# A change to a kernel

A Trainium2 kernel in raw Bass. Each change is traced through the code before it is run; then its result is given, and at the end why.

## The inputs

From the reference program:

~~~python
D_MODEL = 1024
BATCH = 1
SEQ = 512
DEPTH = 1
HEAD_DIM = 64
MIX_WIDTH = D_MODEL
NSA_WIDTH = MIX_WIDTH // 2
DSA_WIDTH = MIX_WIDTH - NSA_WIDTH
NSA_HEADS = NSA_WIDTH // HEAD_DIM
NSA_KV_HEADS = 2
NSA_KV_W = NSA_KV_HEADS * HEAD_DIM
DSA_HEADS = DSA_WIDTH // HEAD_DIM
DSA_KV_HEADS = 2
DSA_KV_W = DSA_KV_HEADS * HEAD_DIM
IDX_HEADS = 4
IDX_DIM = 64
CMP_BLOCK = 32
CMP_STRIDE = 16
CMP_HIDDEN = 256
SEL_BLOCK = 64
SEL_TOPN = 16
WINDOW = 512
DSA_TOPK_MAX = 256
ROPE_THETA = 10000.0
EPS = 1e-6
Q_BLOCK = 128
SEL_Q_BLOCK = 64
NEG = -1e30
FORCE = 1e6
ATTN_SCALE = HEAD_DIM ** -0.5
IN_WIDTHS = (NSA_WIDTH, NSA_KV_W, NSA_KV_W, NSA_KV_W, NSA_KV_W, NSA_KV_W, NSA_KV_W,
             3 * NSA_HEADS, NSA_WIDTH,
             DSA_WIDTH, DSA_KV_W, DSA_KV_W, IDX_HEADS * IDX_DIM, IDX_DIM, IDX_HEADS, DSA_WIDTH)
IN_COLS = sum(IN_WIDTHS)
DEPTH_2 = 2
LRU_WIDTH = D_MODEL
LRU_BLOCKS = 8
LRU_BLOCK_W = LRU_WIDTH // LRU_BLOCKS
CONV_W = 4
LRU_C = 8.0
MLA_HEADS = 8
def setup_inputs(seed=0):
    out = dict(first_inputs(seed))
    for name, value in second_inputs(seed + 1).items():
        if name != "x":
            out[name + "_2"] = value
    return out
def setup_inputs(seed=0):
    import zlib
    import numpy as np
    out = dict(_drawn_inputs(seed))
    spreads = {}
    factors = {'norm_gain': 8.0,
     'nsa_q_gain': 8.0,
     'nsa_kc_gain': 31.504,
     'nsa_ks_gain': 8.0,
     'nsa_kw_gain': 8.0,
     'cmp_pe_k': 8.0,
     'cmp_k_b1': 29.639,
     'cmp_pe_v': 12.041,
     'cmp_v_b1': 64.0,
     'dsa_q_gain': 8.0,
     'dsa_k_gain': 8.0,
     'conv_b_2': 200.0,
     'lru_ba_2': 200.0,
     'lru_bx_2': 200.0,
     'q_norm_g_2': 64.0,
     'kv_norm_g_2': 64.0,
     'final_norm_g_2': 143.72,
     'b_ada_2': 7.228,
     'conv_w_2': 7.153,
     'lru_wa_2': 64.0,
     'lru_wx_2': 22.332,
     'lru_a_param_2': 64.0,
     'w_ffn_in_2': 8.0,
     'w_ffn_out_2': 8.0}
    for name, (base, spread) in spreads.items():
        noise = np.random.default_rng([zlib.crc32(name.encode()), seed]).standard_normal(out[name].shape)
        drawn = base * np.exp(spread * noise) if base else spread * noise
        out[name] = __import__('jax').numpy.asarray(drawn.astype(out[name].dtype))
    for name, factor in factors.items():
        out[name] = (out[name] * factor).astype(out[name].dtype)
    return out
~~~

## The kernel

This version passes the check below. Parts that the changes do not touch are left out, as marked.

~~~python
import math
from contextlib import ExitStack
import numpy as np
import concourse.bass as bass
from concourse import mybir
ALU = mybir.AluOpType
ACT = mybir.ActivationFunctionType
F32 = mybir.dt.float32
F32R = mybir.dt.float32r
BF16 = mybir.dt.bfloat16
I32 = mybir.dt.int32
AX_X = mybir.AxisListType.X
P = 128
D = 1024
KD = D // P
S = 512
NT = S // P
HEADS = 8
DH = 64
HALF = DH // 2
NCMP = 32
CMP_STRIDE, CMP_BLOCK, CMP_HID = 16, 32, 256
TOPK = 128
QK = 192
Q_RANK, KV_RANK = 256, 128
DFF = 2816
FT = DFF // P
FH = FT // 2
LAYERS = 2
LRU_C = 8.0
NEG = -1e30
TAKEN = -3.0e38
EPS = 1e-6
THETA = 10000.0
RAW_RING = 7
SPLIT_RING = 4
ADA = 48
def stream_order():
    order = []
    ada = [("ada", 0, i) for i in range(ADA)]
    for g in P1_ORDER:
        for s in range(4):
# ... lines 43 to 49 stand in the diff
    for layer in range(LAYERS):
        if layer + 1 < LAYERS:
            ada += [("ada", layer + 1, i) for i in range(ADA)]
        order += [("kvq", layer, s) for s in range(4)]
        for q in range(4):
            order += [("xl", layer, 2 * q), ("xl", layer, 2 * q + 1)]
            order += [("ga", layer, n) for n in GA_BESIDE[q]] + [("lg", layer, q)]
        order += [("ga", layer, n) for n in range(5, KD)]
        order += [("gb", layer, n) for n in range(KD)]
        order += [("uqr", layer), ("uv", layer)]
        order += [("hd", layer, n) for n in range(4)]
        if layer == 0:
            order += [ada.pop(0) for _ in MLA_ADA]
        for n in range(KD):
            order.append(("o2", layer, n))
            if layer == 0:
                order += [ada.pop(0) for _ in range((0, 1, 2, 2, 2, 1, 0, 0)[n])]
        for half in range(2):
            for f in range(half * FH, half * FH + FH):
                for kind in ("fg", "fu"):
                    order.append((kind, layer, f))
                    if ada:
                        order.append(ada.pop(0))
            for s in range(FH):
                order.append(("fo", layer, half, s))
                if ada:
# ... lines 76 to 82 stand in the diff
GA_BESIDE = ((0, 1), (2,), (3,), (4,))
P1_ORDER = (0, 1, 4, 2, 3, 5, 6)
STREAM = stream_order()
SLOT = {key: n for n, key in enumerate(STREAM)}
WEIGHTS = [key for key in STREAM if key[0] not in ("ada", "cw")]
WSLOT = {key: n for n, key in enumerate(WEIGHTS)}
assert len(STREAM) % RAW_RING == 0
def fo_slot(layer, half, n):
    return ("fo", layer, half, (n * FH + FH - 1) // 8)
def in_attention(key):
    return key[:2] == ("ada", 0) and key[2] // 8 in (0, MLA_CB)
def vector_splits(key):
    return key[0] == "gb" or (key[0] == "ga" and key[2] >= 5)
def next_norm(layer):
    return f"m{layer + 1}" if layer + 1 < LAYERS else "fin"
def mod_points():
    anchors = [("o1", n) for n in range(KD)] + [("o2", 0, n) for n in range(KD)]
    for half in range(2):
        anchors += [("fu", 0, f) for f in range(half * FH, half * FH + FH)]
        anchors += [fo_slot(0, half, n) for n in range(KD)]
    anchors = list(dict.fromkeys(anchors))
    out = {}
# ... lines 105 to 112 stand in the diff
    return out
MODS = mod_points()
PB_ADA, PCONV_W, PCONV_B, PBA, PBX, PA, PQG, PKVG, PCOLS = 0, 48, 80, 88, 96, 104, 112, 114, 115
G_Q, G_KC, G_KS, G_KW, G_QD, G_KD, G_ONE, G_ROWS = 0, 1, 2, 3, 4, 5, 6, 7
SEMAPHORES = (
    "step", "consts", "x_in0", "x_in1", "x_in2", "x_in3", "x_in4", "w0_in", "w0_lo", "gain_in", "passed", "normed", "stored", "ada", "w_hi", "square", "sq_added", "n1_added", "norm_consts", "head_sq", "head_sq_read", "ada_scaled", "ada_sum", "pool_set",
    "read_act", "full", "ca", "read_dve", "gmix", "h_hi", "lru_par", "lru_w", "topk", "iscore", "cos_sin",
    "cmp_shift", "cmp_exp", "nmax", "mix_hi", "x_new", "conv", "xc_hi", "tanh", "lru_a", "one_aa", "mult",
    "ya_gated", "c_hi", "y_full", "y_hi", "hid", "hid_hi", "x_half", "h_lo", "yb", "y_lo", "cmp_p", "xc_lo",
    "p_norm", "hid_lo", "w_used", "gated_in",
)
UNITS1 = [(b, j, g, qt) for b in (0, 1) for j in range(4) for qt in range(NT) for g in range(2)]
UNITS1 += [(2, j, g, qt) for qt in range(NT) for j in range(4) for g in range(2)]
O1_SPLITS = (75, 80, 88)
CMP_START = (32, 40, 48, 56)
CMP_MASK, CMP_EXP, CMP_NORM, CMP_TURN, CMP_MOVE, CMP_PV, CMP_ADD = 0, 1, 2, 4, 4, 6, 6
TOPK_UNITS = tuple(range(2, 50, 3))
assert len(TOPK_UNITS) == TOPK // 8
HEAD_GROUPS = {1: 384, 2: 512, 3: 512}
def head_square(g, tt):
    return NT * list(HEAD_GROUPS).index(g) + tt
def cmp_tile(u, step):
    return CMP_START.index(u - step) if u - step in CMP_START else None
T_LAG, O_LAG = 3, 4
RING = 4
def evictor(v):
    return "read_dve" if v % 4 == 3 else "read_act"
UNITS2 = [(h, qt) for h in range(HEADS) for qt in range(NT)]
def program(nc, a, known):
    note = {}
    with ExitStack() as ctx:
        base = (nc.sbuf_base + 63) // 64 * 64
        KB = 1024
        def at(name, shape, dt, off):
            return nc.alloc_sbuf_tensor_at(name, shape, dt, offset=base + int(off))
        X = at("X", [P, KD, S], F32, 0)
        HH = at("HH", [P, KD, S], F32R, 16 * KB)
        HL = at("HL", [P, KD, S], F32R, 32 * KB)
        RAW = [at(f"RAW{i}", [P, 1024], F32, (48 + 4 * i) * KB) for i in range(RAW_RING)]
        split0 = 48 + 4 * RAW_RING
        WH = [at(f"WH{i}", [P, 1024], F32R, (split0 + 8 * i) * KB) for i in range(SPLIT_RING)]
# ... lines 154 to 163 left out
        vec1 = small("vec1", [P, 3 * KD], F32)
# ... lines 165 to 215 left out
        MIX = w("MIX", [P, NT, D], F32, 8)
# ... lines 217 to 244 left out
        CQH = at("CQH", [P, 2, S], F32R, 25 * KB)
        CKH = at("CKH", [P, S], F32R, 29 * KB)
# ... lines 247 to 257 left out
        landed = [ctx.enter_context(nc.semaphore(f"slot_landed{i}")) for i in range(RAW_RING)]
        sem = {name: ctx.enter_context(nc.semaphore(name)) for name in SEMAPHORES}
        step = sem["step"]
        count = dict.fromkeys(SEMAPHORES, 0)
        def mark(name, *key, by=1):
            count[name] += by
            note[(name,) + key] = count[name]
            return by
        def value(*key):
            if known and key not in known:
                raise KeyError(key)
            return known.get(key, 1)
# ... lines 270 to 272 left out
        def ring(key):
            return SLOT[key] % RAW_RING
        def loads(key):
            return 16 * (SLOT[key] // RAW_RING + 1)
# ... lines 277 to 279 left out
        def raw(key):
            return RAW[SLOT[key] % RAW_RING]
# ... lines 282 to 289 left out
        def accumulator(layer, cb):
            return ACC3[:] if (layer, cb) == (0, MLA_CB) else ACC[:, cb % 2, :]
# ... lines 292 to 295 left out
        def _(sp):
            def load(dst, src):
                sp.dma_start(dst, src).then_inc(sem["consts"], mark("consts", by=16))
            sp.dma_start(RAW[0][:, 0:512], a["stream"][0][:, 0:512]).then_inc(sem["w0_in"], mark("w0_in", by=16))
            sp.dma_start(RAW[0][:, 512:1024], a["stream"][0][:, 512:1024]).then_inc(landed[0], 16)
            for s in range(1, 4):
                sp.dma_start(RAW[s][:], a["stream"][s]).then_inc(landed[s], 16)
            for dst, name in ((ones, "ones"), (ident, "ident")):
                sp.dma_start(dst[:], a[name]).then_inc(sem["norm_consts"], mark("norm_consts", by=16))
# ... lines 305 to 318 left out
            for s in range(4, RAW_RING):
                sp.dma_start(RAW[s][:], a["stream"][s]).then_inc(landed[s], 16)
            with sp.Fori(1, len(STREAM) // RAW_RING) as i:
                for s in range(RAW_RING):
                    sp.wait_ge(sem["passed"], i * RAW_RING + (s + 1 - RAW_RING))
                    sp.dma_start(RAW[s][:], a["stream"][bass.ds(i * RAW_RING + s, 1)].rearrange(
                        "o p c -> (o p) c")).then_inc(landed[s], 16)
# ... lines 326 to 330 left out
        def _(pool):
            at_slot = [0]
            by_vector = [None]
            def pass_through(key, ahead=SPLIT_RING - 1):
                pass_to(SLOT[WEIGHTS[min(WSLOT[key] + ahead, len(WEIGHTS) - 1)]] + 1)
            def pass_to(end):
                while at_slot[0] < end:
                    k = STREAM[at_slot[0]]
                    if in_attention(k):
                        pool.wait_ge(sem["ada_scaled"], value("ada_scaled", k[2]))
                        if k[2] % 8:
                            add_ada(k)
                    elif k[0] == "ada":
                        pool.wait_ge(sem["ada"], value("ada", *k[1:]))
                    elif k[0] == "cw":
                        pool.wait_ge(*last_use(k))
                    elif vector_splits(k):
                        mark("passed", *k)
                        at_slot[0] += 1
                        by_vector[0] = k
                        continue
                    else:
                        if by_vector[0]:
                            pool.wait_ge(sem["passed"], value("passed", *by_vector[0]))
                            by_vector[0] = None
                        pool.wait_ge(sem["w_hi"], value("w_hi", *k))
                        nc.gpsimd.tensor_tensor(lo(k)[:], raw(k)[:], hi(k)[:].bitcast(F32),
                                                ALU.subtract).then_inc(sem["passed"], mark("passed", *k))
                        at_slot[0] += 1
                        continue
                    pool.wait_ge(sem["passed"], max(1, count["passed"]))
                    pool.sem_inc(sem["passed"], 1)
                    count["passed"] += 1
                    at_slot[0] += 1
            def add_ada(k):
                i = k[2]
                acc = accumulator(0, i // 8)
                pool.wait_ge(sem["pool_set"], max(1, count["pool_set"]))
                nc.gpsimd.tensor_tensor(acc, acc, raw(k)[:], ALU.add).then_inc(sem["ada_sum"], mark("ada_sum", i))
                pool.wait_ge(sem["ada_sum"], value("ada_sum", i))
            def add_squares(tag, sq, total, key_of=None):
                for k in range(1, KD - 1):
                    if key_of:
                        pass_through(key_of(k))
                    pool.wait_ge(sem["square"], value("square", tag, k))
                    if k > 1:
                        pool.wait_ge(sem["sq_added"], value("sq_added", tag, k - 1))
                    nc.gpsimd.tensor_tensor(total[:], sq[:, 0, :] if k == 1 else total[:],
                                            sq[:, k % 2, :], ALU.add).then_inc(
                        sem["sq_added"], mark("sq_added", tag, k))
                if key_of:
                    pass_through(key_of(KD - 1))
            nc.gpsimd.memset(TKM[:], 0.0).then_inc(sem["pool_set"], mark("pool_set", "tkm"))
            nc.gpsimd.memset(VBLK[:], 0.0).then_inc(sem["pool_set"], mark("pool_set", 0))
            nc.gpsimd.memset(KC2[:], 0.0).then_inc(sem["pool_set"], mark("pool_set", 1))
            for s in range(4):
                mark("passed", *STREAM[s])
            at_slot[0] = 4
            pool.wait_ge(sem["passed"], value("passed", *STREAM[3]))
            for kv in range(2):
                pass_through(("p1", (4, 2)[kv], 3))
                pool.wait_ge(sem["consts"], value("consts", "all"))
                pool.wait_ge(sem["read_act"], value("read_act", "tc", kv))
                if kv:
                    pool.wait_ge(sem["full"], value("full", "hid", 0))
                for i in range(2):
                    src = KC2[:, :, 16 * i:16 * i + 16 * NCMP].rearrange(
                        "p g (c b t) -> p b g c t", b=8, t=2)[:, :, :, :, 0]
                    nc.gpsimd.tensor_tensor(
                        CA[:, 8 * i:8 * i + 8, :].rearrange("p b (g c) -> p b g c", g=2), src,
# ... lines 401 to 407 stand in the diff
                nc.gpsimd.memset(KT[0:DH, 2 * i + 1, :], 0.0).then_inc(sem["pool_set"], mark("pool_set", 2 + i))
            pass_through(("o1", 0), 0)
            for qt in range(NT):
                pool.wait_ge(sem["read_dve"], value("read_dve", "o", 1, UNITS1.index((2, 3, 1, qt))))
                pool.wait_ge(sem["read_act"], value("read_act", "p1", 6, qt))
                nc.gpsimd.tensor_tensor(MIX[:, qt, :], MIX[:, qt, :], Z[:, qt, :], ALU.mult).then_inc(
                    sem["gmix"], mark("gmix", qt))
            add_squares("m0", SQT, SQ2, lambda k: ("o1", k))
            for layer in range(LAYERS):
                pass_through(("gb", layer, KD - 1))
                pool.wait_ge(sem["ya_gated"], value("ya_gated", layer, KD - 1))
                pool.wait_ge(sem["passed"], max(1, count["passed"]))
                nc.gpsimd.memset(KPE[DH:P, 0, :], 0.0)
                nc.gpsimd.memset(KPE[0:DH, 1, :], 0.0).then_inc(sem["pool_set"], mark("pool_set", "kpe", layer))
                pool.wait_ge(sem["pool_set"], value("pool_set", "kpe", layer))
                pass_through(("hd", layer, 3))
                add_squares(f"f{layer}", SQT, SQ2, lambda k: ("o2", layer, k))
                add_squares(next_norm(layer), SQT, SQ2, lambda k: fo_slot(layer, 1, k))
        @block.scalar
        def _(act):
            split_next = [0]
            def split_through(key, ahead=SPLIT_RING - 1):
                last = min(WSLOT[key] + ahead, len(WEIGHTS) - 1)
                while split_next[0] <= last:
                    k = WEIGHTS[split_next[0]]
                    act.wait_ge(landed[ring(k)], loads(k))
                    if split_next[0] >= SPLIT_RING:
                        act.wait_ge(*last_use(WEIGHTS[split_next[0] - SPLIT_RING]))
                    nc.scalar.activation(hi(k)[:], raw(k)[:], ACT.Copy).then_inc(sem["w_hi"], mark("w_hi", *k))
                    split_next[0] += 1
            def evict(dst, *key, func=ACT.Copy, **kw):
                act.wait_ge(sem["full"], value("full", *key))
                b = bank_of(*key)
                n = int(np.prod(dst.shape[1:]))
                return nc.scalar.activation(dst, b[0:dst.shape[0], 0:n], func, **kw).then_inc(
                    sem["read_act"], mark("read_act", *key))
            def square(tag, k, sq):
                if tag == "n1":
                    if k >= 4:
                        act.wait_ge(sem["n1_added"], value("n1_added", tag, max(1, k - 4)))
                    dst = first_square(k)
                else:
                    if k >= 2:
                        act.wait_ge(sem["sq_added"], value("sq_added", tag, max(1, k - 2)))
                    dst = sq[:, k % 2, :]
                nc.scalar.activation(dst, X[:, k, :], ACT.Square, scale=float(D) ** -0.5).then_inc(
                    sem["square"], mark("square", tag, k))
            def norm_hi(tag, tmp, shift):
                for k in range(KD):
                    act.wait_ge(sem["normed"], value("normed", tag, k))
                    ins = nc.scalar.activation(HH[:, k, :], tmp[:, k % 2, :], ACT.Identity, bias=shift[:, k:k + 1])
                    ins.then_inc(sem["h_hi"], mark("h_hi", tag, k))
            nc.scalar.dma_start(vec1[:], a["vec1"]).then_inc(sem["gain_in"], mark("gain_in", by=16))
# ... lines 461 to 466 left out
            nc.scalar.activation(TKM[:], TKM[:], ACT.Identity)
            act.wait_ge(sem["gain_in"], value("gain_in"))
            def scaled_input(k):
                nc.scalar.activation(HH[:, k, :], X[:, k, :], ACT.Identity, scale=vec1[:, k:k + 1]).then_inc(
                    sem["h_hi"], mark("h_hi", "n1", k))
            first = ("p1", 0, 0)
# ... lines 473 to 475 left out
            nc.scalar.activation(hi(first)[:, 0:512], raw(first)[:, 0:512], ACT.Copy).then_inc(
# ... lines 477 to 479 left out
            act.wait_ge(landed[0], loads(first))
            nc.scalar.activation(hi(first)[:, 512:1024], raw(first)[:, 512:1024], ACT.Copy).then_inc(
                sem["w_hi"], mark("w_hi", *first))
            split_next[0] = 1
            for s in range(1, 4):
# ... lines 485 to 487 left out
                split_through(("p1", 0, s), 0)
            for k in range(KD):
                square("n1", k, None)
            split_through(("p1", 1, 0), 0)
# ... lines 492 to 495 left out
            nc.scalar.activation(lt[:, 1], lt[:, 0], ACT.Exp, scale=-1.0).then_inc(
                sem["lru_par"], mark("lru_par", 1))
            split_through(("p1", 1, 3), 0)
            def evict_group(g):
                split_through(("p1", g, 3), 0 if g in (2, 3, 6) else SPLIT_RING - 1)
                if g == 0:
                    act.wait_ge(step, value("rstd", "n1"))
                for tt in range(NT):
                    act.wait_ge(sem["full"], value("full", "p1", g, tt))
                    b = bank_of("p1", g, tt)
                    rstd = stat[:, 1, tt:tt + 1]
                    if g == 0:
                        nc.scalar.activation(MISC[:, tt, :], b[:, 0:384], ACT.Identity, scale=rstd)
                        nc.scalar.activation(gate[:, tt, 24:28], b[:, 408:412], ACT.Identity,
                                             scale=stat[:, 2, tt:tt + 1])
                        nc.scalar.activation(gate[:, tt, 0:24], b[:, 384:408], ACT.Sigmoid, scale=rstd).then_inc(
                            sem["read_act"], mark("read_act", "p1", g, tt))
                    elif g < 5:
                        if g in HEAD_GROUPS:
                            i = head_square(g, tt)
                            if i >= 4:
                                act.wait_ge(sem["head_sq_read"], value("head_sq_read", i - 4))
                            n = HEAD_GROUPS[g]
                            nc.scalar.activation(HSQ[:, i % 4, 0:n], b[:, 0:n], ACT.Square, scale=rstd).then_inc(
                                sem["head_sq"], mark("head_sq", i))
                        evict(G[g][:, tt, :], "p1", g, tt, func=ACT.Identity, scale=rstd)
                    else:
                        act.wait_ge(sem["iscore"], value("iscore", 3, 3))
                        evict(Z[:, tt, (g - 5) * 512:(g - 4) * 512], "p1", g, tt, func=ACT.Silu, scale=rstd)
            def relus(qt):
                n = (qt + 1) * P
                for h in range(1, 4):
                    if qt > 1:
                        act.wait_ge(sem["iscore"], value("iscore", qt - 1, h))
                    evict(RELU[:, h - 1, 0:n], "idx", qt, h, func=ACT.Relu)
            def shift_in(kv):
                act.wait_ge(sem["full"], value("full", "tc", kv))
                b = bank_of("tc", kv)
                act.wait_ge(sem["pool_set"], value("pool_set", 1))
                if kv:
                    act.wait_ge(sem["ca"], value("ca", 0, 1))
                for g in range(2):
# ... lines 538 to 543 stand in the diff
            evict_group(1)
            for i in range(3):
                evict(QIT[:, i, :] if i < 2 else KIT[:], "ti", i)
            evict_group(4)
            relus(1)
            shift_in(0)
            evict_group(2)
            relus(2)
            relus(3)
            split_through(("p1", 3, 0))
            evict(HID[0:2 * NCMP, 0, :], "hid", 0, func=ACT.Silu)
            shift_in(1)
            evict_group(3)
            split_through(("p1", 5, 1), 0)
            evict(HID[0:2 * NCMP, 1, :], "hid", 1, func=ACT.Silu)
            for kv in range(2):
                evict(HIDT[:, kv].rearrange("p c t -> p (c t)"), "ht", kv)
            evict(CK[0:2 * NCMP, 0, :], "co", 0)
            act.wait_ge(sem["full"], value("full", "co", 1))
            b = bank_of("co", 1)
            act.wait_ge(sem["pool_set"], value("pool_set", 0))
            for g in range(2):
                for r in range(4):
                    last = nc.scalar.activation(VBLK[32 * r:32 * r + 32, g, DH * r:DH * r + DH],
# ... lines 568 to 573 stand in the diff
                b = bank_of("tk", i)
                nc.scalar.activation(KT[0:DH, 2 * i, :], b[0:DH, :], ACT.Copy)
                nc.scalar.activation(KT[DH:P, 2 * i + 1, :], b[DH:P, :], ACT.Copy).then_inc(
                    sem["read_act"], mark("read_act", "tk", i))
            for i in range(4):
                evict(QNT[:, i, :], "tqn", i)
            act.wait_ge(sem["full"], value("full", "tkc"))
            b = bank_of("tkc")
            nc.scalar.activation(KCT[0:DH, :], b[0:DH, 0:NCMP], ACT.Copy)
            nc.scalar.activation(KCT[DH:P, :], b[0:DH, NCMP:2 * NCMP], ACT.Copy).then_inc(
# ... lines 584 to 603 stand in the diff
                v = u - T_LAG
                if v >= 0 and evictor(v) == "read_act":
                    if v >= RING:
                        act.wait_ge(sem["full"], value("full", "o", 1, v - RING))
                    evict(PT1[:, v % RING, 0:(UNITS1[v][3] + 1) * P], "t", 1, v)
                if u < len(UNITS1):
                    n = (UNITS1[u][3] + 1) * P
                    act.wait_ge(sem["nmax"], value("nmax", 1, u))
                    if u >= RING:
                        act.wait_ge(sem["full"], value("full", "t", 1, u - RING))
                    act.wait_ge(sem["full"], value("full", "s", 1, u))
                    b = bank_of("s", 1, u)
                    nc.scalar.activation(PR[:, u % RING, 0:n], b[:, 0:n], ACT.Exp, bias=nmax[:, u % 8:u % 8 + 1],
                                         accum_out=rsum[:, u % 8:u % 8 + 1]).then_inc(
                        sem["read_act"], mark("read_act", "s", 1, u))
                qt = cmp_tile(u, CMP_EXP)
                if qt is not None:
                    act.wait_ge(sem["cmp_shift"], value("cmp_shift", qt))
                    nc.scalar.activation(PC[:, qt % 2], PC[:, qt % 2], ACT.Exp).then_inc(
                        sem["cmp_exp"], mark("cmp_exp", qt))
                qt = cmp_tile(u, CMP_MOVE)
                if qt is not None:
# ... lines 626 to 633 stand in the diff
                nc.scalar.activation(HH[:, i, :], b[:], ACT.Copy).then_inc(sem["mix_hi"], mark("mix_hi", i))
            for n in range(KD):
                split_through(("o1", n))
                act.wait_ge(sem["x_new"], value("x_new", "m0", n))
                square("m0", n, SQT)
            for layer in range(LAYERS):
                L = layer
                def vec(col):
                    return par[:, L, col:col + 1]
                split_through(("kvq", L, 0), 0)
                norm_hi(f"m{L}", NTMP, mod[:, L, 0:KD])
                split_through(("kvq", L, 3))
                for tt in range(NT):
                    evict(KVR[:, tt, :], "kvq", L, tt)
                def decays(ns):
                    for n in ns:
                        act.wait_ge(sem["tanh"], value("tanh", L, n))
                        nc.scalar.activation(LR[:, n, :], LR[:, n, :], ACT.Exp, scale=csc[:, L, n:n + 1]).then_inc(
                            sem["lru_a"], mark("lru_a", L, n))
                def roots(ns):
                    for n in ns:
                        act.wait_ge(sem["one_aa"], value("one_aa", L, n))
                        nc.scalar.activation(YA[:, n, :], YA[:, n, :], ACT.Sqrt, scale=-1.0).then_inc(
                            sem["mult"], mark("mult", L, n))
                for q in range(4):
                    split_through(("xl", L, 2 * q))
                    for n in (2 * q, 2 * q + 1):
                        split_through(("xl", L, n))
                        act.wait_ge(sem["conv"], value("conv", L, n))
                        if n >= 2:
                            act.wait_ge(sem["full"], value("full", "li", L, n - 2))
                        nc.scalar.activation(XCH[:, n % 2, :], XC[:, n, :], ACT.Copy).then_inc(
                            sem["xc_hi"], mark("xc_hi", L, n))
                    for n in GA_BESIDE[q]:
                        split_through(("ga", L, n))
                        evict(SG[:, n, :], "ga", L, n, func=ACT.Sigmoid)
                    split_through(("lg", L, q))
                    for n in (2 * q, 2 * q + 1):
                        evict(LR[:, n, :], "lr", L, n, func=ACT.Sigmoid, bias=vec(PBA + n))
                        if n >= 4:
                            act.wait_ge(sem["gated_in"], value("gated_in", L, n - 4))
                        evict(LI[:, n % 4, :], "li", L, n, func=ACT.Sigmoid, bias=vec(PBX + n))
                        act.wait_ge(sem["read_act"], value("read_act", "lr", L, n))
                        nc.scalar.activation(YA[:, n, :], LR[:, n, :], ACT.Tanh, scale=csc[:, L, n:n + 1]).then_inc(
# ... lines 678 to 683 left out
                for n in range(5, KD):
                    split_through(("ga", L, n))
                    evict(SG[:, n, :], "ga", L, n, func=ACT.Sigmoid)
                roots(range(4, KD))
                for n in range(KD):
                    split_through(("gb", L, n))
                    act.wait_ge(sem["ya_gated"], value("ya_gated", L, n))
                    evict(SG[:, n, :], "gb", L, n, func=ACT.Sigmoid)
                for i in range(3):
                    act.wait_ge(sem["full"], value("full", "tc2", L, i))
                    b = bank_of("tc2", L, i)
                    dst = CQH[:, i, :] if i < 2 else CKH[:]
                    nc.scalar.activation(dst, b[:], ACT.Identity, scale=vec(PQG + i)).then_inc(
# ... lines 697 to 702 left out
                split_through(("uqr", L))
                for tt in range(NT):
                    evict(QRR[:, tt, :], "qr", L, tt, scale=float(QK) ** -0.5)
                split_through(("uv", L))
# ... lines 707 to 709 left out
                for h in range(2):
                    evict(QN[:, h, :], "qn", L, h, scale=float(QK) ** -0.5)
                for i in range(4):
                    evict(QRT[:, i, :], "tq", L, i)
                for u in range(len(UNITS2) + O_LAG):
# ... lines 715 to 743 left out
                    if u < len(UNITS2):
                        h, qt = UNITS2[u]
                        if L == 0 and u in MLA_ADA:
                            scale_ada(8 * MLA_CB + MLA_ADA.index(u))
                        if L == 0 and u in MLA_O2:
                            split_through(("o2", L, MLA_O2.index(u)), 0)
                        if qt == 1 and 1 <= h < HEADS - 1:
                            split_through(("hd", L, 3) if h > 1 and L == 0 else ("hd", L, (h + 1) // 2),
                                          0 if L == 0 and h > 1 else SPLIT_RING - 1 - (L == 0))
                            act.wait_ge(sem["full"], value("full", "s", 2 + L, 4 * (h - 1) + 3))
                            evict(QN[:, (h + 1) % 2, :], "qn", L, h + 1, scale=float(QK) ** -0.5)
                for n in range(KD):
                    split_through(("o2", L, n))
# ... lines 757 to 759 left out
                for half in range(2):
                    for f in range(half * FH, half * FH + FH):
                        split_through(("fg", L, f))
# ... lines 763 to 765 left out
                        split_through(("fu", L, f))
# ... lines 767 to 769 left out
                    for n in range(KD):
                        split_through(fo_slot(L, half, n))
# ... lines 772 to 778 left out
        def _(dve):
            V = nc.vector
            ada_next = [0]
            ada_list = [k for k in STREAM if k[0] == "ada" and not in_attention(k)]
            def ada_through(key, behind=1):
                while ada_next[0] < len(ada_list) and SLOT[ada_list[ada_next[0]]] <= SLOT[key] + behind:
                    ada_one()
            def ada_one():
                k = ada_list[ada_next[0]]
                _, layer, i = k
                cb, r = divmod(i, 8)
                acc = accumulator(layer, cb)
                c = vec1[:, 2 * KD + r:2 * KD + r + 1]
                dve.wait_ge(landed[ring(k)], loads(k))
                if r == 0:
                    if cb >= 2 and (layer, cb) != (0, MLA_CB + 2):
                        dve.wait_ge(sem["full"], value("full", "mod", layer, cb - 2, 1))
                    elif cb < 2 and layer:
                        dve.wait_ge(sem["full"], value("full", "mod", layer - 1, ADA // 8 - 2 + cb, 1))
                    ins = V.tensor_scalar(acc, raw(k)[:], c, None, ALU.mult)
                else:
                    dve.wait_ge(sem["ada"], value("ada", layer, i - 1))
                    ins = V.scalar_tensor_tensor(out=acc, in0=raw(k)[:], scalar=c, in1=acc, op0=ALU.mult,
                                                 op1=ALU.add)
                ins.then_inc(sem["ada"], mark("ada", layer, i))
                ada_next[0] += 1
            def mods(key):
                for layer, cb in MODS.get(key, ()):
                    cols = mod[:, layer, 8 * cb:8 * cb + 8]
                    for h in range(2):
                        dve.wait_ge(sem["full"], value("full", "mod", layer, cb, h))
                        b = bank_of("mod", layer, cb, h)
                        V.tensor_reduce(cols[:, 4 * h:4 * h + 4], b[:].rearrange("p (c k) -> p c k", c=4), AX_X,
                                        ALU.add).then_inc(sem["read_dve"], mark("read_dve", "mod", layer, cb, h))
                    dve.wait_ge(sem["read_dve"], value("read_dve", "mod", layer, cb, 1))
                    V.tensor_tensor(cols, cols, par[:, layer, PB_ADA + 8 * cb:PB_ADA + 8 * cb + 8],
                                    ALU.add).then_inc(step, 1)
                    dve.wait_ge(step, own())
                    if cb in (1, 4):
                        V.tensor_scalar(sc1[:, layer, cb // 4, :], cols, 1.0, None, ALU.add).then_inc(step, 1)
# ... lines 819 to 861 left out
            def norm(tag, tmp, gain, shift):
# ... lines 863 to 871 left out
                for k in range(KD + 1):
                    if k < KD:
                        dst = tmp(k)
                        if k >= 2 and tag != "fin":
                            dve.wait_ge(sem["h_lo"], value("h_lo", tag, k - 2))
                        ins = V.scalar_tensor_tensor(out=dst, in0=X[:, k, :], scalar=gain[:, k:k + 1], in1=b[:],
# ... lines 878 to 885 left out
            def tables(tab, cs, row, scale, parts=P):
                nt = cs.shape[2]
                g = [spread(gains[0:parts, row, HALF * i:HALF * i + HALF], "p (o d) -> p o d", [parts, nt, HALF])
                     for i in range(2)]
                for out, src, s, gi in ((tab[:, 0, :, 0:HALF], 0, scale, 0), (tab[:, 0, :, HALF:DH], 0, scale, 1),
                                        (tab[:, 1, :, 0:HALF], 1, -scale, 1), (tab[:, 1, :, HALF:DH], 1, scale, 0)):
# ... lines 892 to 910 left out
            def tmp4(i, x4, buf=None):
                _, A, B, _ = x4.shape
# ... lines 913 to 919 left out
            def head_sums(g, tt, out):
                i = head_square(g, tt)
# ... lines 922 to 925 left out
                V.tensor_reduce(out, src, AX_X, ALU.add).then_inc(sem["head_sq_read"], mark("head_sq_read", i))
                dve.wait_ge(sem["head_sq_read"], value("head_sq_read", i))
# ... lines 928 to 951 left out
            def first_lows(k):
                dve.wait_ge(sem["h_hi"], value("h_hi", "n1", k))
                V.scalar_tensor_tensor(out=HL[:, k, :], in0=X[:, k, :], scalar=vec1[:, k:k + 1],
                                       in1=HH[:, k, :].bitcast(F32), op0=ALU.mult, op1=ALU.subtract).then_inc(
                    sem["h_lo"], mark("h_lo", "n1", k))
            slot = ("p1", 0, 0)
            first_lows(0)
            dve.wait_ge(sem["w_hi"], value("w_hi", *slot, 0))
            V.tensor_tensor(lo(slot)[:, 0:512], raw(slot)[:, 0:512], hi(slot)[:, 0:512].bitcast(F32),
# ... lines 961 to 963 left out
            V.tensor_tensor(lo(slot)[:, 512:1024], raw(slot)[:, 512:1024], hi(slot)[:, 512:1024].bitcast(F32),
                            ALU.subtract).then_inc(sem["passed"], 1)
            for s in range(1, 4):
                first_lows(2 * s)
                first_lows(2 * s + 1)
                slot = ("p1", 0, s)
                dve.wait_ge(sem["w_hi"], value("w_hi", *slot))
                dve.wait_ge(sem["passed"], value("passed", "p1", 0, s - 1))
                V.tensor_tensor(lo(slot)[:], raw(slot)[:], hi(slot)[:].bitcast(F32), ALU.subtract).then_inc(
# ... lines 973 to 1021 left out
            for t in range(0, NT, 2):
                dve.wait_ge(sem["read_act"], value("read_act", "p1", 0, t + 1))
# ... lines 1024 to 1061 left out
            def rope_keys():
# ... lines 1063 to 1065 left out
                dve.wait_ge(sem["read_act"], value("read_act", "p1", 1, 3))
                for i, row in enumerate((G_KS, G_KW, G_KD)):
                    x4 = G[1][:, :, i * P:(i + 1) * P].rearrange("p a (b d) -> p a b d", d=DH)
                    tables(TAB, CS1, row, 1.0)
# ... lines 1070 to 1073 left out
            def rope_queries(g, row):
                tables(TAB, CS1, row, DH ** -0.5)
# ... lines 1076 to 1079 left out
                for t in range(NT):
                    dve.wait_ge(sem["read_act"], value("read_act", "p1", g, t))
# ... lines 1082 to 1106 left out
            def take_topk(qt):
                for _ in range(TOPK // 8):
# ... lines 1109 to 1153 left out
            for u in range(nU + O_LAG):
# ... lines 1155 to 1170 left out
                if v >= 0 and v % 2:
                    br, j, _, qt = UNITS1[v]
# ... lines 1173 to 1180 left out
                    for g in range(2):
# ... lines 1182 to 1186 left out
                        if br == 1:
                            dst = MIX[:, qt, head * DH:(head + 1) * DH]
                            V.scalar_tensor_tensor(out=dst, in0=b[:, 0:DH], scalar=cc, in1=dst, op0=ALU.mult,
                                                   op1=ALU.add).then_inc(
                                sem["read_dve"], mark("read_dve", "o", 1, unit))
                        else:
                            first = (8 + head if br else head) * DH
                            dst = MIX[:, qt, first:first + DH]
                            V.tensor_scalar(dst, b[:, 0:DH], cc, None, ALU.mult).then_inc(
                                sem["read_dve"], mark("read_dve", "o", 1, unit))
                mods(("att", u))
# ... lines 1198 to 1254 left out
            for layer in range(LAYERS):
# ... lines 1256 to 1302 left out
                def gate_in(n):
                    dve.wait_ge(sem["read_act"], value("read_act", "li", L, n))
                    V.tensor_tensor(XC[:, n, :], XC[:, n, :], LI[:, n % 4, :], ALU.mult).then_inc(
                        sem["gated_in"], mark("gated_in", L, n))
                def split_low(kind, n):
                    slot = (kind, L, n)
                    dve.wait_ge(sem["w_hi"], value("w_hi", *slot))
                    dve.wait_ge(sem["passed"], value("passed", *STREAM[SLOT[slot] - 1]))
                    V.tensor_tensor(lo(slot)[:], raw(slot)[:], hi(slot)[:].bitcast(F32), ALU.subtract).then_inc(
# ... lines 1312 to 1319 left out
                def recur(n):
# ... lines 1321 to 1324 left out
                    dve.wait_ge(sem["gated_in"], value("gated_in", L, n))
# ... lines 1326 to 1452 left out
            norm("fin", lambda k: YA[:, k, :], vec1[:, KD:2 * KD], None)
        @block.tensor
        def _(pe):
# ... lines 1456 to 1494 left out
            def dense_pair(keys, tag):
# ... lines 1496 to 1498 left out
                for k in range(KD):
# ... lines 1500 to 1506 left out
                    for i, key in enumerate(keys):
                        w_hi, _ = wpair(key, k * P, P)
# ... lines 1509 to 1512 left out
            def dense(key, chunks, x):
# ... lines 1514 to 1519 left out
                for slot in dict.fromkeys(s for s, _ in chunks):
# ... lines 1521 to 1531 left out
            def tokens(kind, slots, width, tag):
                b = []
                for s, slot in enumerate(slots):
                    halves = slot == ("p1", 0, 0)
                    order = [(tt, c) for tt in range(NT) for c in range(2)]
                    if halves:
                        order = [(tt, c) for c in range(2) for tt in range(NT)]
# ... lines 1539 to 1541 left out
                    for tt, c in order:
# ... lines 1543 to 1590 left out
            def warm(tag, i, n):
                if tag != "fin":
                    b = claim("warm", tag, i)
                    for _ in range(n):
                        nc.tensor.matmul(b[:], identb[:], keep[:], start=True, stop=True)
            def mods(key):
                for layer, cb in MODS.get(key, ()):
                    if in_attention(("ada", layer, 8 * cb + 7)):
                        pe.wait_ge(sem["ada_sum"], value("ada_sum", 8 * cb + 7))
                    else:
                        pe.wait_ge(sem["ada"], value("ada", layer, 8 * cb + 7))
                    acc = accumulator(layer, cb)
                    for h in range(2):
                        turn(("mod", layer, cb, h), [acc[:, (4 * h + c) * P:(4 * h + c + 1) * P] for c in range(4)])
            def project(g):
                tokens(("p1", g), [("p1", g, s) for s in range(4)], 412 if g == 0 else 512, "n1")
            def index(qt):
                n = (qt + 1) * P
                for h in range(4):
                    pe.wait_ge(sem["read_act"], value("read_act", "ti", 2))
                    b = claim("idx", qt, h)
                    r = slice(DH * (h % 2), DH * (h % 2) + DH)
                    full(nc.tensor.matmul(b[:, 0:n], QIT[r, h // 2, qt * P:(qt + 1) * P], KIT[r, 0:n],
                                          start=True, stop=True), "idx", qt, h)
            def hidden(kv):
# ... lines 1616 to 1618 left out
                for i in range(16):
                    slot = ("cw", kv, i // 4)
                    pe.wait_ge(landed[ring(slot)], loads(slot))
                    last = nc.tensor.matmul(b[0:2 * NCMP, 0:CMP_HID], CA[:, i, :],
                                            raw(slot)[:, (i % 4) * CMP_HID:(i % 4 + 1) * CMP_HID],
# ... lines 1624 to 1636 left out
            index(1)
            pe.wait_ge(sem["read_act"], value("read_act", "p1", 1, 3))
            turn(("tc", 0), [G[1][:, tt, 384:512] for tt in range(NT)])
            project(2)
            index(2)
            index(3)
            hidden(0)
            pe.wait_ge(sem["read_act"], value("read_act", "p1", 4, 3))
# ... lines 1645 to 1680 left out
            for u in range(nU + O_LAG):
                mods(("att", u))
# ... lines 1683 to 1887 left out
def lay_out(v):
    A = {k: np.asarray(x) for k, x in v.items()}
# ... lines 1890 to 1912 left out
    for g, cols in groups.items():
        for s, x in enumerate(rows(w[:, cols])):
            slots[("p1", g, s)] = x
# ... lines 1916 to 1920 left out
    for L in range(LAYERS):
# ... lines 1922 to 1948 left out
        ada = A["w_ada_2"][L].reshape(KD, P, 6, 1024)
        for cb in range(6):
            for k in range(KD):
                slots[("ada", L, 8 * cb + k)] = ada[k, :, cb]
# ... lines 1953 to 1960 left out
    vec1 = np.concatenate([col(A["norm_gain"][0]), col(A["final_norm_g_2"]), col(A["c_2"][0])], 1)
# ... lines 1962 to 1976 left out
    return {
        "xt": A["x"][0].T.reshape(KD, P, S).transpose(1, 0, 2), "stream": stream, "ones": np.ones((P, P), f),
        "ident": np.eye(P, dtype=f), "causal": np.where(i[None, :] <= i[:, None], 0.0, NEG).astype(f),
        "vec1": vec1, "par": par, "freq": freq[None], "pos": A["positions_2"],
# ... lines 1981 to 1983 left out
def kernel(**inputs):
# ... lines 1985 to 1988 left out
    for _ in range(2):
# ... lines 1990 to 1997 left out
~~~

## The check

Each version is built for the chip and then run in the instruction-level simulator with its race detector on. The run must end, and the outputs must be finite and agree with the reference within bounds. A version can fail by a data race, a semaphore race, a deadlock, NaN or inf, wrong values, a read of memory that it has not written, or a refusal by the build. The simulator fills memory that was never written with NaN and refuses most reads of bytes that still belong to an earlier tile.

## Change 1, to the kernel above

~~~diff
--- before.py
+++ after.py
@@ -43,7 +43,7 @@
             order.append(("p1", g, s))
             if (g, s) in ((2, 3), (5, 1)):
                 order += [("cw", g // 5, i) for i in range(4)]
-    order += [ada.pop(0) for _ in ATT_ADA]
+    order += [ada.pop(0) for _ in range(8)]
     for n in range(KD):
         order.append(("o1", n))
         order += [ada.pop(0) for _ in range((2, 3, 3, 3, 3, 2, 0, 0)[n])]
@@ -76,7 +76,7 @@
                     order.append(ada.pop(0))
         assert not ada
     return order
-ATT_ADA = tuple(range(4, 76, 9))
+MODS_ATT = 8
 MLA_ADA = (7, 9, 12, 15, 17, 20, 22, 24)
 MLA_O2 = (26, 28, 30)
 MLA_CB = 3
@@ -105,8 +105,8 @@
     for layer in range(LAYERS):
         for cb in range(ADA // 8):
             last = 8 * cb + 7
-            if layer == 0 and last < len(ATT_ADA):
-                key = ("att", ATT_ADA[last] + 4)
+            if layer == 0 and cb == 0:
+                key = ("att", MODS_ATT)
             else:
                 key = next(k for k in anchors if SLOT[k] > SLOT[("ada", layer, last)] + (k[0] not in ("o1", "o2")))
             out.setdefault(key, []).append((layer, cb))
@@ -401,7 +401,7 @@
                         pe2[:, kv, 8 * i:8 * i + 8].rearrange("p (b o q) -> p b o q", o=1, q=1).broadcast_to(
                             [P, 8, 2, NCMP]),
                         ALU.add).then_inc(sem["ca"], mark("ca", kv, i))
-            pass_through(("p1", 6, 3), 0)
+            pass_to(SLOT[("ada", 0, 7)] + 1)
             pool.wait_ge(sem["full"], value("full", "p1", 6, NT - 1))
             for i in range(3):
                 nc.gpsimd.memset(KT[DH:P, 2 * i, :], 0.0)
@@ -538,6 +538,20 @@
                     nc.scalar.activation(KC2[0:DH, g, 0:S], b[g * DH:(g + 1) * DH, :], ACT.Copy)
                     last = nc.scalar.activation(KC2[DH:P, g, 0:S - 1], b[g * DH:(g + 1) * DH, 1:S], ACT.Copy)
                 last.then_inc(sem["read_act"], mark("read_act", "tc", kv))
+            def scale_ada(i):
+                k = ("ada", 0, i)
+                cb, row = divmod(i, 8)
+                act.wait_ge(landed[ring(k)], loads(k))
+                if row:
+                    dst = raw(k)[:]
+                else:
+                    dst = accumulator(0, cb)
+                    if cb:
+                        act.wait_ge(sem["gated_in"], value("gated_in", 0, KD - 1))
+                    else:
+                        act.wait_ge(sem["head_sq_read"], value("head_sq_read", head_square(3, NT - 1)))
+                nc.scalar.activation(dst, raw(k)[:], ACT.Identity, scale=vec1[:, 2 * KD + row:2 * KD + row + 1]).then_inc(
+                    sem["ada_scaled"], mark("ada_scaled", i))
             evict_group(0)
             act.wait_ge(sem["lru_w"], value("lru_w"))
             nc.scalar.activation(lt[:, 3], lt[:, 2], ACT.Ln).then_inc(sem["lru_par"], mark("lru_par", 2))
@@ -568,6 +582,8 @@
                                                 b[32 * g:32 * g + 32, 0:DH], ACT.Copy)
             last.then_inc(sem["read_act"], mark("read_act", "co", 1))
             evict_group(5)
+            for i in range(8):
+                scale_ada(i)
             evict_group(6)
             for i in range(3):
                 act.wait_ge(sem["full"], value("full", "tk", i))
@@ -584,20 +600,6 @@
                 sem["read_act"], mark("read_act", "tkc"))
             act.wait_ge(step, value("angles"))
             nc.scalar.activation(cs2[:], cs2[:], ACT.Sin).then_inc(sem["cos_sin"], mark("cos_sin"))
-            def scale_ada(i):
-                k = ("ada", 0, i)
-                cb, row = divmod(i, 8)
-                act.wait_ge(landed[ring(k)], loads(k))
-                if row:
-                    dst = raw(k)[:]
-                else:
-                    dst = accumulator(0, cb)
-                    if cb:
-                        act.wait_ge(sem["gated_in"], value("gated_in", 0, KD - 1))
-                    else:
-                        act.wait_ge(sem["head_sq_read"], value("head_sq_read", head_square(3, NT - 1)))
-                nc.scalar.activation(dst, raw(k)[:], ACT.Identity, scale=vec1[:, 2 * KD + row:2 * KD + row + 1]).then_inc(
-                    sem["ada_scaled"], mark("ada_scaled", i))
             for u in range(len(UNITS1) + T_LAG):
                 if u in O1_SPLITS:
                     split_through(("o1", O1_SPLITS.index(u)), 0)
@@ -626,8 +628,6 @@
                     if qt >= 2:
                         act.wait_ge(sem["full"], value("full", "cpv", qt - 2))
                     evict(PTC[:, qt % 2, :], "ct", qt)
-                if u in ATT_ADA:
-                    scale_ada(ATT_ADA.index(u))
             for i in range(KD):
                 act.wait_ge(sem["full"], value("full", "tm", i))
                 b = bank_of("tm", i)
~~~

### Trace

1. The hunks.
- Hunk 1: `stream_order` pops `range(8)` ada slots after the p1 groups, the same count as `range(4, 76, 9)`, which is 4, 13, …, 67. STREAM is unchanged.
- Hunk 2: `ATT_ADA` gives way to `MODS_ATT = 8`.
- Hunk 3: the key of block (0, 0) moves from ("att", 71) to ("att", 8). It touches `mods` on PE and DVE, `ada_sum`, `full`, `read_dve`, the "mod" banks.
- Hunk 4: the Pool call before the KT memsets passes through ("ada", 0, 7) instead of ("p1", 6, 3). It touches `passed`, `w_hi`, `ada_scaled`, `ada_sum`, RAW, ACC.
- Hunks 5 and 7: `scale_ada` is defined earlier, body unchanged.
- Hunk 6: `scale_ada(0..7)` is issued on ScalarE between `evict_group(5)` and `evict_group(6)`. It touches `landed`, `head_sq_read`, RAW, `ACC[:, 0, :]`.
- Hunk 8: the calls inside the attention loop are removed, and their `landed` and `head_sq_read` waits move with them.

2. Slot numbers. `P1_ORDER = (0, 1, 4, 2, 3, 5, 6)`, four slots each, with four cw slots after (2, 3) and four after (5, 1).
- g0: 0–3; g1: 4–7; g4: 8–11; g2: 12–15; cw0: 16–19; g3: 20–23.
- (5,0) 24, (5,1) 25; cw1: 26–29; (5,2) 30, (5,3) 31.
- g6: 32–35; ada 0–7: 36–43; ("o1", 0): 44.
WSLOT skips cw and ada: g0 0–3, g1 4–7, g4 8–11, g2 12–15, g3 16–19, g5 20–23, g6 24–27, ("o1", 0) 28.

3. When an ada slot is loaded. The SP loop has `sp.wait_ge(sem["passed"], i * RAW_RING + (s + 1 - RAW_RING))`, so slot n = 7i + s waits for `passed` ≥ n − 6. Each slot adds one to `passed` in stream order, so passing slot m gives the value m + 1, and slot n needs slot n − 7 passed.
- ada 0, slot 36 (i = 5, s = 1): `passed` ≥ 30, slot 29, the last cw1.
- ada 2, slot 38: ≥ 32, slot 31, ("p1", 5, 3).
- ada 3, slot 39: ≥ 33, slot 32, ("p1", 6, 0).
- ada 6, slot 42 (i = 6, s = 0): ≥ 36, slot 35, ("p1", 6, 3).
- ada 7, slot 43: ≥ 37, slot 36, ada 0 itself.
Ring check: slot 42 uses RAW[0], as does slot 35, and `loads` is 16 × 7 = 112.

4. How Pool passes a p1 slot. In `pass_to` it takes the last branch: `pool.wait_ge(sem["w_hi"], value("w_hi", *k))`, then the subtract with `.then_inc(sem["passed"], …)`. So slots 32–35 pass only after ScalarE has issued the `w_hi` copy for ("p1", 6, 0..3). The only printed producer is `split_through` on ScalarE.

5. How far has ScalarE split at the new calls?
- `evict_group(0)` and `evict_group(1)`: 3 + 3 = 6, already reached by `split_through(("p1", 1, 3), 0)` at 7; then 7 + 3 = 10.
- `evict_group(4)`: 11 + 3 = 14. `evict_group(2)`: ahead 0, 15.
- `split_through(("p1", 3, 0))`: 16 + 3 = 19. `evict_group(3)`: ahead 0, 19.
- `split_through(("p1", 5, 1), 0)`: 21.
- `evict_group(5)`: 5 is not in `(2, 3, 6)`, so ahead is 3 and `last` = 23 + 3 = 26, which is ("p1", 6, 2), slot 34.
WSLOT 27, ("p1", 6, 3), is split only by `split_through(("p1", g, 3), 0 …)` at the head of `evict_group(6)`. The ScalarE lines from `evict_group(0)` to `evict_group(6)` are all printed and hold no other split.

6. Running `for i in range(8): scale_ada(i)` with the split at 26. Each call opens with `act.wait_ge(landed[ring(k)], loads(k))`.
- i = 0: slot 36 needs slot 29 passed. The split of WSLOT 26 (slot 34) already needed slot 27 passed, and 28, 29 are cw slots waiting on `last_use(k)`, whose definition is left out. The `hidden(1)` result was evicted earlier on ScalarE, so the printed lines show no block here.
- i = 1, 2: slots 30, 31 need `w_hi` of WSLOT 22, 23, issued.
- i = 3, 4, 5: slots 39, 40, 41 need slots 32, 33, 34, `w_hi` of WSLOT 24, 25, 26, issued inside `evict_group(5)`. Pool reaches them, since `pass_to(SLOT[("ada", 0, 7)] + 1)` runs to 44.
- i = 6: waits `landed[0]` ≥ 112. That DMA waits `passed` ≥ 36. Pool raises `passed` from 35 to 36 only after `w_hi` of ("p1", 6, 3). That copy is in `evict_group(6)`, behind `scale_ada(6)` in ScalarE's program.

7. Can anything else lift `passed` to 36? The VectorE increments belong to slots 0–3 and to the `vector_splits` slots gb and ga ≥ 5, which wait on `w_hi` much later in the stream. Pool's `sem_inc` for ada slots 36 onward comes after slot 35 in its `while` loop. Can `landed[0]` reach 112 early? Slots 0, 7, 14, 21, 28, 35 give 6 × 16 = 96; the first half of slot 0 goes to `w0_in`. The seventh load is slot 42. The Trainium skill, page "PSUM — Partial Sum Buffer", states that the ScalarE queue is strict FIFO, so the split cannot overtake the wait. The cycle is: ScalarE waits `landed[0]` ≥ 112 (stuck at 96), SP waits `passed` ≥ 36 (stuck at 35), Pool waits `w_hi` for ("p1", 6, 3), ScalarE never issues it. PE also stalls on group 6's last slot.

8. Could an earlier fault come first? The accesses before the stall are `scale_ada(0..5)`.
- i = 0 writes `ACC[:, 0, :]` after `head_sq_read` for `head_square(3, 3)` = 4 × 2 + 3 = 11. VectorE needs `head_sq` 11 from `evict_group(3)`, which is issued earlier. The offsets of ACC and of its other tenants are left out, so an overlap beyond HSQ cannot be tested.
- i = 1..5 scale RAW in place: slots 37–41 in RAW[2..6]. The earlier tenants, slots 30–34, were read by the ScalarE copy and the Pool subtract; the DMA waited `passed`, which follows `w_hi`, and ScalarE waits `landed`. That chain orders the write.
- `vec1` is SBUF, read as a scale after `act.wait_ge(sem["gain_in"], …)`.
- `add_ada` is never reached, as Pool stops at slot 35.

9. Build matters. `ATT_ADA` stood in hunks 1, 2, 3 and 8 and is removed from each; the printed lines show no other use. `scale_ada` is defined before its first call and still in scope for `MLA_ADA`. `len(STREAM)` is unchanged, so the assert on `RAW_RING` holds. The keys ("ada_scaled", i) are still marked for 0..7.

10. Remaining places. Pool would now wait for all eight scalings before the KT memsets, and `mods(("att", 8))` on PE waits `ada_sum` for i = 7, both consistent with the new order. Neither is reached.

11. Weighing. The cycle of steps 6 and 7 rests on printed lines and counts only, and holds on every schedule. A race on ACC at `scale_ada(0)` would be met earlier but depends on offsets that are left out and has a guarding wait, so it ranks below. The run should stop with ScalarE at `scale_ada(6)`, a deadlock.

Verdict before the run: it deadlocks (chance of passing: 2 in 100).

### Result

The version deadlocked.

~~~text
DeadlockException: Deadlock detected!
simulate(): machine quiescent with 52 timeline(s) still parked — deadlock:
  core 0 I-1532: parked on SemWait { wait: SyncWait { sync_type: semaphore, id: 100, ant_name: Some("slot_landed0"), wait_mode: sem_ge_imm, wait_value: Some(112), wait_reg: None }, receive_overhead_ns: 8 }
  core 0 I-17320: parked on SemWait { wait: SyncWait { sync_type: semaphore, id: 117, ant_name: Some("passed"), wait_mode: sem_ge_reg, wait_value: None, wait_reg: Some("SP_tmp_195") }, receive_overhead_ns: 0 }
  core 0 I-366: parked on SemWait { wait: SyncWait { sync_type: semaphore, id: 121, ant_name: Some("w_hi"), wait_mode: sem_ge_imm, wait_value: Some(29), wait_reg: None }, receive_overhead_ns: 35 }
  core 0 I-4778: parked on SemWait { wait: SyncWait { sync_type: semaphore, id: 132, ant_name: Some("full"), wait_mode: sem_ge_imm, wait_value: Some(61), wait_reg: None }, receive_overhead_ns: 7 }
[cut]
~~~

## Trying a fix

Steps 5 to 7 found it: `scale_ada(6)` waits `slot_landed0` for 112, the SP wait on `passed` is register-held, and Pool waits `w_hi` for 29, the mark of ("p1", 6, 3). The missing split must precede the scalings; the printed message is cut.

~~~diff
--- before.py
+++ after.py
@@ -583,4 +583,5 @@
             last.then_inc(sem["read_act"], mark("read_act", "co", 1))
             evict_group(5)
+            split_through(("p1", 6, 3), 0)
             for i in range(8):
                 scale_ada(i)
~~~

The added split needs slot 35 loaded and ("p1", 5, 3) used; group 5 is already evicted. `w_hi` then reaches 29, Pool passes slot 35, and slot 42 can load; slot 43 needs only ada 0 passed. The split in `evict_group(6)` becomes empty. The parked wait shows that calls 0 to 5 got past their waits. The remaining risk is `mods` at ("att", 8), whose bank order and buffer tenants are left out. Chance of passing: 77 in 100.

The patched version passed the check.

The patched version passed, which confirms that the one added split removes the cycle and that `mods` at ("att", 8) was no fault; it was not run on a chip. It cures the fault and keeps the early scalings; the copy for ("p1", 6, 3) now stands before them instead of after. The try said that the split must precede the scalings; by the counts of step 6 it has to precede only `scale_ada(6)`, since calls 0 to 5 do not wait on that copy. That 29 is that copy's mark counts two for the first slot, and one of those marks stands in a partly left-out line.

## Why change 1 failed

The deciding rule comes from the SP loop, `sp.wait_ge(sem["passed"], i * RAW_RING + (s + 1 - RAW_RING))`: slot n is loaded only once slot n − 7 has been passed, and Pool passes a p1 slot only behind its `w_hi` copy. Before the change `scale_ada` ran in the attention loop, after `evict_group(6)` had issued the last of those copies. A chip would hang too (not run): the waits are the kernel's own, and the Trainium skill, page "Debugging Trainium Hangs", names unsatisfiable semaphore waits as a cause of hangs.

The trace in hindsight. Steps 5 and 6 decided it, with the ring count of steps 3 and 7, and they hold. Step 6 at i = 0 rested on the left-out `last_use`; the stall at `scale_ada(6)` shows that slots 28 and 29 did pass. Step 8's doubt on ACC rested on left-out offsets; the patched version keeps `scale_ada(0)` with the same `head_sq_read` wait, and the check found no race there. The waits that step 10 left unreached were met in that version.

To carry over. When consumers of a ring-buffered stream are moved earlier on an engine, compute for each the slot n − `RAW_RING` that must be released first, and check that every instruction of that engine on which the release waits (here the `w_hi` copy that Pool needs before it raises `passed`) stands earlier in that engine's program.
